# A change to a kernel

A Trainium2 kernel in Tile. Each change is traced through the code before it is run; then its result is given, and at the end why.

## The inputs

From the reference program:

~~~python
D_MODEL = 1024
BATCH = 1
SEQ = 1024
DEPTH = 2
CHUNK = 64
Q_BLOCK = 128
EPS = 1e-6
ROPE_THETA = 10000.0
RET_HEADS = 4
RET_HEAD_DIM = 64
RET_WIDTH = RET_HEADS * RET_HEAD_DIM
MLA_HEADS = 8
MLA_NOPE = 64
MLA_ROPE = 32
MLA_V = 64
MLA_WIDTH = MLA_HEADS * MLA_V
MLA_Q_RANK = 256
MLA_KV_RANK = 128
GLA_HEADS = 4
GLA_DK = 32
GLA_DV = 64
GLA_KWIDTH = GLA_HEADS * GLA_DK
GLA_WIDTH = GLA_HEADS * GLA_DV
GLA_GATE_RANK = 16
GLA_TAU = 16.0
MIX_WIDTH = RET_WIDTH + MLA_WIDTH + GLA_WIDTH
RET_SPLIT = (RET_WIDTH, RET_WIDTH, RET_WIDTH, RET_WIDTH)
MLA_SPLIT = (MLA_Q_RANK, MLA_KV_RANK, MLA_ROPE, MLA_WIDTH)
GLA_SPLIT = (GLA_KWIDTH, GLA_KWIDTH, GLA_WIDTH, GLA_GATE_RANK, GLA_WIDTH)
IN_COLS = sum(RET_SPLIT) + sum(MLA_SPLIT) + sum(GLA_SPLIT)
kernel_name = "hybrid_retention_mla_gla_streaming_block"
_drawn_inputs = setup_inputs
def setup_inputs(seed: int = 0) -> dict:
    key = jax.random.key(seed)
    ks = jax.random.split(key, 16)
    f32 = jnp.float32
    def normal(k, shape, scale):
        return jax.random.normal(k, shape, f32) * scale
    def gain(k, shape):
        return 1.0 + 0.02 * jax.random.normal(k, shape, f32)
    x = normal(ks[0], (BATCH, SEQ, D_MODEL), 1.0)
    c = normal(ks[1], (BATCH, D_MODEL), 1.0)
    offset = jax.random.randint(ks[2], (BATCH, 1), 0, 4096, dtype=jnp.int32)
    positions = offset + jnp.arange(SEQ, dtype=jnp.int32)[None, :]
    norm_w = gain(ks[3], (DEPTH, D_MODEL))
    ada_w = normal(ks[4], (DEPTH, D_MODEL, 3 * D_MODEL), 0.5 * D_MODEL ** -0.5)
    ada_b = normal(ks[5], (DEPTH, 3 * D_MODEL), 0.02)
    w_in = normal(ks[6], (DEPTH, D_MODEL, IN_COLS), D_MODEL ** -0.5)
    mla_q_norm = gain(ks[7], (DEPTH, MLA_Q_RANK))
    w_uq = normal(ks[8], (DEPTH, MLA_Q_RANK, MLA_HEADS * (MLA_NOPE + MLA_ROPE)), MLA_Q_RANK ** -0.5)
    mla_kv_norm = gain(ks[9], (DEPTH, MLA_KV_RANK))
    w_ukv = normal(ks[10], (DEPTH, MLA_KV_RANK, MLA_HEADS * (MLA_NOPE + MLA_V)), MLA_KV_RANK ** -0.5)
    gla_w_g2 = normal(ks[11], (DEPTH, GLA_GATE_RANK, GLA_KWIDTH), GLA_GATE_RANK ** -0.5)
    gla_b_g2 = normal(ks[12], (DEPTH, GLA_KWIDTH), 0.02)
    gla_norm = gain(ks[13], (DEPTH, GLA_DV))
    w_out = normal(ks[14], (DEPTH, MIX_WIDTH, D_MODEL), MIX_WIDTH ** -0.5)
    final_norm = gain(ks[15], (D_MODEL,))
    return {"x": x, "c": c, "positions": positions, "norm_w": norm_w, "ada_w": ada_w,
            "ada_b": ada_b, "w_in": w_in, "mla_q_norm": mla_q_norm, "w_uq": w_uq,
            "mla_kv_norm": mla_kv_norm, "w_ukv": w_ukv, "gla_w_g2": gla_w_g2,
            "gla_b_g2": gla_b_g2, "gla_norm": gla_norm, "w_out": w_out,
            "final_norm": final_norm}
def setup_inputs(seed=0):
    import zlib
    import numpy as np
    out = dict(_drawn_inputs(seed))
    spreads = {}
    factors = {'norm_w': 7.575,
     'ada_b': 2.802,
     'mla_q_norm': 8.0,
     'w_uq': 2.831,
     'mla_kv_norm': 8.0,
     'gla_b_g2': 8.0,
     'gla_norm': 8.0,
     'final_norm': 2.865}
    for name, (base, spread) in spreads.items():
        noise = np.random.default_rng([zlib.crc32(name.encode()), seed]).standard_normal(out[name].shape)
        drawn = base * np.exp(spread * noise) if base else spread * noise
        out[name] = jnp.asarray(drawn.astype(out[name].dtype))
    for name, factor in factors.items():
        out[name] = (out[name] * factor).astype(out[name].dtype)
    return out
~~~

## The kernel

This version passes the check below. Parts that the changes do not touch are left out, as marked.

~~~python
import numpy as np
import concourse.bass as bass
from concourse import mybir
F32 = mybir.dt.float32
F32R = mybir.dt.float32r
I32 = mybir.dt.int32
AF = mybir.ActivationFunctionType
ALU = mybir.AluOpType
AX = mybir.AxisListType
S = 1024
D = 1024
DEPTH = 2
KT = D // 128
EPS = 1e-6
RH, RD = 4, 64
MH, NOPE, ROPE, MV = 8, 64, 32, 64
GH, GDK, GDV = 4, 32, 64
CHUNK = 64
# ... lines 19 to 26 stand in the diff
def _mtiles():
    t = {}
    halves = np.arange(RH)[:, None] * RD + np.arange(32)[None, :]
    for n, o in (("rq", RQ), ("rk", RK)):
# ... lines 31 to 41 left out
    pt = -np.ones(128, np.int64)
# ... lines 43 to 47 left out
MT = _mtiles()
MIDX = {n: i for i, n in enumerate(MT)}
def _constants():
    i = np.arange(128)
    lg = np.log1p(-np.exp2(-5.0 - np.arange(RH)))
    same = (i[:, None] // CHUNK) == (i[None, :] // CHUNK)
# ... lines 54 to 57 left out
    qw = np.stack([np.exp(lg[2 * a + i // 64][:, None] * (i[None, :] + 1.0)) for a in range(2)], 1)
    sg = np.stack([np.exp(lg[2 * a + i // 64] * 128.0) for a in range(2)], 1)
    bd = (i[:, None] // GDK == (np.arange(256)[None, :] // GDV)).astype(np.float64)
    hm = (i[:, None] // GDK == np.arange(GH)[None, :]).astype(np.float64)
# ... lines 62 to 75 stand in the diff
        off[n] = (o, a.shape[1])
        o += a.shape[1]
        cols.append(a.astype(np.float32))
# ... lines 79 to 93 stand in the diff
        cols = MT[n]
        ok = cols >= 0
        wp[:, :, m * 128 + np.nonzero(ok)[0]] = w_in[:, :, cols[ok]]
    A["wi"] = wp.reshape(L, KT, 128, len(MT), 128).transpose(0, 3, 2, 1, 4).reshape(L, len(MT), 128, 1024)
    wv = np.stack([w_in[:, :, RV:RV + 256], w_in[:, :, GV:GV + 256]], 1)
    A["wv"] = wv.reshape(L, 2, 2, 4, 128, 256).transpose(0, 1, 2, 4, 3, 5).reshape(L, 2, 2, 128, 1024)
    A["wo"] = w_out.reshape(L, KT, 128, KT, 128).transpose(0, 3, 2, 1, 4).reshape(L, KT, 128, 1024)
    uq = w_uq.reshape(L, 256, MH, 96)
    uqp = np.concatenate([uq[..., :64].reshape(L, 256, 512), uq[..., 64:80].reshape(L, 256, 128),
                          uq[..., 80:96].reshape(L, 256, 128)], -1)
# ... lines 104 to 111 stand in the diff
    def col(v):
# ... lines 113 to 126 stand in the diff
    def __init__(self, tc, A, dbg=None):
        self.tc, self.nc, self.A = tc, tc.nc, A
        self.dbg = dbg or (lambda *a: None)
        self.n = 0
        self.lab = ""
    def nm(self, b):
        self.n += 1
        return f"{self.lab}{b}_{self.n}"
    def sl(self, shape=(128, 1024), dt=F32, name="s"):
        return self.sp.tile(list(shape), dt, tag="s", name=self.nm(name))
    def pt(self, shape=(128, 512), dt=F32, name="p"):
        return self.pp.tile(list(shape), dt, tag="p", name=self.nm(name))
    def sm(self, shape, name="sm", dt=F32):
        return self.smp.tile(list(shape), dt, tag=f"sm{int(np.prod(shape[1:]))}", name=self.nm(name))
    def ps(self, tag="mm", shape=(128, 512)):
        return self.psp[tag].tile(list(shape), F32, tag=tag, name=self.nm("ps" + tag))
# ... lines 143 to 158 left out
    def cst(self, n):
        o, w = COFF[n]
        return self.c[:, o:o + w]
    def vcol(self, n, i):
        o = VO[n] + i
# ... lines 164 to 195 stand in the diff
        c3 = float(np.float32(two_pi - c1 - c2))
        magic = 12582912.0
# ... lines 198 to 205 stand in the diff
                nc.vector.scalar_tensor_tensor(ang, kk, -cc, ang, ALU.mult, ALU.add)
            nc.vector.tensor_scalar(ang, ang, 3.1415925, -3.1415925, ALU.min, ALU.max)
            s, h, co = self.sl(name="sin"), self.sl(name="hs"), self.sl(name="cos")
            nc.scalar.activation(s, ang, AF.Sin)
# ... lines 210 to 225 left out
    def logsig(self, out, z, t):
        nc = self.nc
        nc.vector.scalar_tensor_tensor(t, z, -1.0, z, ALU.mult, ALU.min)
        nc.scalar.activation(t, t, AF.Exp)
        nc.scalar.activation(t, t, AF.Ln, bias=1.0)
        nc.vector.scalar_tensor_tensor(out, z, 0.0, t, ALU.min, ALU.subtract)
    def silu(self, out, z, t, u, eng=None):
        nc = self.nc
        self.logsig(u, z, t)
        nc.scalar.activation(u, u, AF.Exp)
        (eng or nc.vector).tensor_tensor(out, z, u, ALU.mult)
# ... lines 237 to 241 left out
        nc.scalar.activation(y, y, AF.Exp, scale=-0.5)
# ... lines 243 to 246 left out
    def split(self, hi, lo, src, eng=None):
        nc = self.nc
        nc.scalar.copy(hi, src)
        (eng or nc.gpsimd).tensor_tensor(lo, src, hi.bitcast(F32), ALU.subtract)
    def move(self, out, in_):
# ... lines 252 to 258 stand in the diff
        self.split(hi[:, :w], lo[:, :w], st[:, :w])
        return hi, lo
    def mm3(self, ps, lh, ll, rh, rl, start, stop):
        mm = self.nc.tensor.matmul
# ... lines 263 to 296 stand in the diff
        if k == 0:
            self.ssq = self.pt(name="ssq")
            nc.scalar.activation(self.ssq, xs, AF.Square)
# ... lines 300 to 303 left out
    def rstd_half(self):
        self.lab = "rstd_"
        ps = self.ps()
        self.nc.tensor.matmul(ps, self.ones, self.ssq, start=True, stop=True)
        y, t = self.pt(name="rstd"), self.pt(name="rt")
        self.rstd(y, ps, float(D), t)
        return y
    def make_h(self, l, hf, y):
        self.lab = "mkh_"
# ... lines 313 to 319 stand in the diff
            nc.vector.scalar_tensor_tensor(g[:, 1, :], t, b, g[:, 0, :].bitcast(F32), ALU.add, ALU.subtract)
            self.h[k][hf] = g
    def proj(self, l, name, evict):
        self.lab = f"p{name}_"
        wh, wl = self.load_w(self.A["wi"][l, MIDX[name]])
        for hf in range(2):
            ps = self.ps()
            for k in range(KT):
                g = self.h[k][hf]
                cs = slice(128 * k, 128 * k + 128)
                self.mm3(ps, wh[:, cs], wl[:, cs], g[:, 0, :], g[:, 1, :], k == 0, k == KT - 1)
            evict(hf, ps)
    def proj_copy(self, l, name, scale=1.0, out=None):
        t = out if out is not None else self.sl(name=name)
        def ev(hf, ps):
            self.nc.scalar.activation(t[:, 512 * hf:512 * hf + 512], ps, AF.Copy, scale=scale)
        self.proj(l, name, ev)
        return t
    def proj_v(self, l, j):
        self.lab = "pv_"
        nc = self.nc
        w = [self.load_w(self.A["wv"][l, j, a]) for a in range(2)]
        out = [self.sl((128, 4, 256), name="v") for _ in range(2)]
        for t in range(8):
            ps = self.ps()
            for k in range(KT):
                g = self.h[k][t // 4]
                ts = slice(128 * (t % 4), 128 * (t % 4) + 128)
                cs = slice(256 * (k % 4), 256 * (k % 4) + 256)
                wh, wl = w[k // 4]
                self.mm3(ps[:, :256], g[:, 0, ts], g[:, 1, ts], wh[:, cs], wl[:, cs], k == 0, k == KT - 1)
# ... lines 351 to 359 stand in the diff
        co, si = tab
        a, b = self.sl(name="ra"), self.sl(name="rb")
# ... lines 362 to 378 left out
    def ret_prep(self, l):
# ... lines 380 to 382 left out
        for n in ("rq", "rk"):
# ... lines 384 to 386 left out
            res.append(self.ret_heads(x1, x2))
        return res[0], res[1], v
    def ret_core(self, q, k, v):
        self.lab = "retc_"
# ... lines 391 to 402 stand in the diff
        for i in range(2):
            for a in range(2):
                nc.gpsimd.memset(st[i][a], 0.0)
        out = [self.sl((128, 4, 256), name="ro") for _ in range(2)]
        for t in range(8):
            ts = slice(128 * t, 128 * t + 128)
# ... lines 409 to 417 left out
            o = self.ps()
            for h in range(4):
# ... lines 420 to 427 stand in the diff
                kt = self.ps()
                for a in range(2):
                    nc.tensor.transpose(kt[:, 128 * a:128 * a + 128], k[a][:, ts], self.cst("ident"))
                ks = self.pt((128, 256), name="rks")
# ... lines 432 to 449 left out
    def head_norm(self, o):
        self.lab = "hnorm_"
        nc = self.nc
        for hf in range(2):
            v = o[hf].rearrange("p t (h e) -> p (t h) e", e=64)
            sq = self.sl((128, 16, 64), name="hsq")
            nc.scalar.activation(sq, v, AF.Square)
            ss, y, t = self.sm([128, 16]), self.sm([128, 16]), self.sm([128, 16])
            nc.vector.tensor_reduce(ss, sq, AX.X, ALU.add)
            self.rstd(y, ss, 64.0, t)
            nc.gpsimd.tensor_tensor(v, v, y.unsqueeze(2).to_broadcast([128, 16, 64]), ALU.mult)
    def head_out(self, o, mixed, w=None):
        self.lab = "hout_"
        nc = self.nc
        for hf in range(2):
            for a in range(2):
                ps = self.ps()
                for tt in range(4):
                    nc.tensor.transpose(ps[:, 128 * tt:128 * tt + 128], o[hf][:, tt, 128 * a:128 * a + 128],
                                        self.cst("ident"))
                m = mixed[a][:, 512 * hf:512 * hf + 512]
                if w is None:
                    nc.vector.tensor_tensor(m, ps, m, ALU.mult)
                else:
                    nc.vector.scalar_tensor_tensor(m, ps, w, m, ALU.mult, ALU.mult)
# ... lines 475 to 518 stand in the diff
        mm = nc.tensor.matmul
        out = [self.sl((128, 4, 256), name="go") for _ in range(2)]
        at = [self.pt((128, 4, 128), name="gat") for _ in range(2)]
# ... lines 522 to 527 left out
        for t in range(8):
            ts = slice(128 * t, 128 * t + 128)
# ... lines 530 to 539 left out
            nc.tensor.transpose(kt[:, :128], kl[:, ts], self.cst("ident"))
            ks = self.pt((128, 128), name="gks")
            nc.scalar.copy(ks, kt[:, :128])
            for h in range(4):
                mm(o[:, 64 * h:64 * h + 64], a[:, h, :], vt[:, 64 * h:64 * h + 64], start=(h == 0), stop=False,
                   skip_group_check=True)
            for cc in range(2):
                ch = 2 * t + cc
# ... lines 548 to 553 left out
                mm(u[:, :256], ks[r, :], vt[r, :], start=True, stop=True)
                um = self.gs.tile([128, 256], F32, tag="gum", name=self.nm("gum"), bufs=2)
                nc.vector.tensor_tensor(um, u[:, :256], self.cst("bd"), ALU.mult)
# ... lines 557 to 563 stand in the diff
        return out
    def lat_norm(self, tiles, wname, wi, d):
        self.lab = "latn_"
        nc = self.nc
        res = [[None, None] for _ in tiles]
        for hf in range(2):
            hs = slice(512 * hf, 512 * hf + 512)
            ss = self.pt(name="lss")
            nc.scalar.activation(ss, tiles[0][:, hs], AF.Square)
            if len(tiles) == 2:
                s2 = self.pt(name="lsq")
# ... lines 575 to 587 left out
    def mla_prep(self, l):
        mq = [self.proj_copy(l, f"mq{i}") for i in range(2)]
        mkv = self.proj_copy(l, "mkv")
        ql = self.lat_norm(mq, "qn", 2 * l, 256)
        kvl = self.lat_norm([mkv], "kvn", l, 128)[0]
        return ql, kvl
    def mla_weights(self, l):
        self.uq = [self.load_w(self.A["wuq"][l, a], 768) for a in range(2)]
        self.ukv = self.load_w(self.A["wukv"][l])
    def uq_mtile(self, ql, m, hf, ps):
        wh, wl = self.uq[m // 3]
        for k in range(2):
# ... lines 600 to 606 stand in the diff
        x = [self.sl(name="qx") for _ in range(2)]
        for i in range(2):
            for hf in range(2):
                ps = self.ps()
# ... lines 611 to 621 stand in the diff
        nc.vector.tensor_tensor(a[0:48, :], pt[0:48, :], co[0:48, :], ALU.mult)
        nc.gpsimd.tensor_tensor(b[0:16, :], pt[32:48, :], si[32:48, :], ALU.mult)
        nc.gpsimd.tensor_tensor(b[32:48, :], pt[0:16, :], si[0:16, :], ALU.mult)
        nc.vector.tensor_tensor(a[0:16, :], a[0:16, :], b[0:16, :], ALU.subtract)
        nc.vector.tensor_tensor(a[32:48, :], a[32:48, :], b[32:48, :], ALU.add)
# ... lines 627 to 638 stand in the diff
        self.lab = "mv_"
        nc = self.nc
        wh, wl = self.ukv
        cs = slice(512 + 256 * g, 768 + 256 * g)
        vs = {}
        for pr in range(2):
            for hf in range(2):
                vh = self.sl((128, 4, 192), F32R, "vh")
                vl = self.sl((128, 4, 192), F32R, "vl")
# ... lines 648 to 650 left out
        for t in range(8):
            ps = self.ps()
            gt = kvl[t // 4]
            ts = slice(128 * (t % 4), 128 * (t % 4) + 128)
            self.mm3(ps[:, :256], gt[:, 0, ts], gt[:, 1, ts], wh[:, cs], wl[:, cs], True, True)
            for pr in range(2):
                vh, vl = vs[pr, t // 4]
                src = ps[:, 128 * pr:128 * pr + 128].rearrange("p (a e) -> p a e", a=2)
                hv = vh[:, t % 4, :].rearrange("p (a e) -> p a e", a=3)[:, 0::2, :]
                lv = vl[:, t % 4, :].rearrange("p (a e) -> p a e", a=3)[:, 0::2, :]
# ... lines 661 to 667 stand in the diff
        for n in ("q", "k"):
            for hf in range(2):
                hs = slice(512 * hf, 512 * hf + 512)
                ps = self.ps()
                if n == "q":
                    self.uq_mtile(ql, pr, hf, ps)
                else:
                    g = kvl[hf]
# ... lines 676 to 696 stand in the diff
            n = 128 * (i + 1)
            for j in range((n + 511) // 512):
                w = min(512, n - 512 * j)
                ps = self.ps()
                nc.tensor.matmul(ps[:, :w], st["qh"][0:96, 128 * i:128 * i + 128],
                                 st["kh"][0:96, 512 * j:512 * j + w], start=True, stop=True)
                last = 512 * j + w == n
                c = w - 64 if last else w
                nc.vector.tensor_reduce(mx[:, i, j:j + 1], ps[:, :c], AX.X, ALU.max)
                if last:
                    nc.vector.tensor_reduce(mx[64:128, i, 2:3], ps[64:128, c:w], AX.X, ALU.max)
# ... lines 708 to 723 stand in the diff
        for hf in range(2):
            acc = self.ps("acc")
            nj = 4 * hf + 4
            for j in range(nj):
                q0 = max(128 * j, 512 * hf)
                w = 512 * (hf + 1) - q0
                qs, ks = slice(q0, q0 + w), slice(128 * j, 128 * j + 128)
                s = self.ps("s")
                mm(s[:, :w], st["kh"][0:97, ks], st["qh"][0:97, qs], start=True, stop=False)
                mm(s[:, :w], st["kh"][0:96, ks], st["ql"][0:96, qs], start=False, stop=False)
# ... lines 734 to 787 stand in the diff
        gran = [[None, None] for _ in range(KT)]
# ... lines 789 to 795 stand in the diff
            t = self.sl(name="x")
            nc.sync.dma_start(t, src[k])
            self.x.append(t)
        self.h = [[None, None] for _ in range(KT)]
        for hf in range(2):
            hs = slice(512 * hf, 512 * hf + 512)
            for m in range(KT):
                self.lab = f"wo{hf}_"
                wh, wl = self.load_w(A["wo"][l, m])
                ps = self.ps()
                for i, k in enumerate(order):
# ... lines 807 to 813 stand in the diff
            if l + 1 < DEPTH:
                self.make_h(l + 1, hf, y)
                if hf == 1:
                    for k in range(KT):
                        nc.sync.dma_start(self.xd[k], self.x[k])
            else:
                for k in range(KT):
                    o = self.pt(name="fo")
                    nc.vector.scalar_tensor_tensor(o, self.x[k][:, hs], self.vcol("fin", k), y, ALU.mult, ALU.mult)
# ... lines 823 to 867 stand in the diff
    import concourse.tile as tile
    from concourse.bass_utils import run_bass_kernel_spmd
    arrays = host_layout(**{k: np.asarray(v) for k, v in inputs.items()})
    nc = bacc.Bacc("TRN2", target_bir_lowering=False, num_devices=1)
    A = {n: nc.dram_tensor(n, a.shape, mybir.dt.from_np(a.dtype), kind="ExternalInput").ap()
         for n, a in arrays.items()}
    A["out"] = nc.dram_tensor("out_0_dram", (KT, 128, S), F32, kind="ExternalOutput").ap()
# ... lines 875 to 879 left out
~~~

## The check

Each version is built for the chip and then run in the instruction-level simulator with its race detector on. The run must end, and the outputs must be finite and agree with the reference within bounds. A version can fail by a data race, a semaphore race, a deadlock, NaN or inf, wrong values, a read of memory that it has not written, or a refusal by the build. The simulator fills memory that was never written with NaN and refuses most reads of bytes that still belong to an earlier tile. Tile gives a tile its slot at its first write; tiles of one tag take their slots in the order in which the code first writes them, while other ready work may be reordered; a deadlock over slots is found when the kernel is built.

## Change 1, to the kernel above

~~~diff
--- before.py
+++ after.py
@@ -19,8 +19,8 @@
 ATT_SCALE = float((NOPE + ROPE) ** -0.5)
 NEG = -3.0e38
 TABLES = "natural_log_exp_and_others"
-NS = 34
-NP = 11
+NS = 30
+NP = 16
 RQ, RK, RV, RZ = 0, 256, 512, 768
 MQ, MKV, MKR, MZ = 1024, 1280, 1408, 1440
 GQ, GK, GV, GG, GZ = 1952, 2080, 2208, 2464, 2480
@@ -62,14 +62,12 @@
     inv = np.stack([10000.0 ** (-(i % 32) / 32.0), 10000.0 ** (-(i % 16) / 16.0)], 1)
     parts = {
         "ident": np.eye(128),
-        "nident": -np.eye(128),
         "dec": dec.reshape(128, -1),
         "kw": np.repeat(kw, RD, axis=1),
         "qw": qw.reshape(128, -1),
         "sg": sg,
         "bd": bd,
         "hm": hm,
-        "inv": inv,
     }
     off, o, cols = {}, 0, []
     for n, a in parts.items():
@@ -79,15 +77,14 @@
     past = same & (i[:, None] <= i[None, :])
     fut = same & (i[:, None] > i[None, :])
     msk = np.concatenate([past, fut], 1).astype(np.int32)
-    return np.ascontiguousarray(np.concatenate(cols, 1)), off, np.ascontiguousarray(msk)
-CST, COFF, MSK = _constants()
+    return np.ascontiguousarray(np.concatenate(cols, 1)), off, np.ascontiguousarray(msk), inv.astype(np.float32)
+CST, COFF, MSK, INV = _constants()
 def host_layout(x, c, positions, norm_w, ada_w, ada_b, w_in, mla_q_norm, w_uq, mla_kv_norm,
                 w_ukv, gla_w_g2, gla_b_g2, gla_norm, w_out, final_norm):
     A = {}
     f = np.float32
     L = DEPTH
     A["xT"] = x[0].T.reshape(KT, 128, S)
-    A["cT"] = c[0].reshape(KT, 128).T
     A["pos"] = np.broadcast_to(positions.astype(np.int32, copy=False).reshape(1, S), (128, S))
     wp = np.zeros((L, D, len(MT) * 128), f)
     for n, m in MIDX.items():
@@ -104,8 +101,7 @@
     A["wuq"] = uqp.reshape(L, 2, 128, 2, 3, 128).transpose(0, 3, 2, 4, 1, 5).reshape(L, 2, 128, 768)
     ukv = w_ukv.reshape(L, 128, MH, 128)
     A["wukv"] = np.concatenate([ukv[..., :64].reshape(L, 128, 512), ukv[..., 64:].reshape(L, 128, 512)], -1)
-    A["aw"] = ada_w.reshape(L, KT, 128, 6, 512).transpose(0, 3, 2, 1, 4).reshape(L, 6, 4, 128, 1024) \
-        if False else ada_w.reshape(L, 4, 2, 128, 6, 512).transpose(0, 4, 1, 3, 2, 5).reshape(L, 6, 4, 128, 1024)
+    A["aw"] = ada_w.reshape(L, 4, 2, 128, 6, 512).transpose(0, 4, 1, 3, 2, 5).reshape(L, 6, 4, 128, 1024)
     g2 = np.zeros((L, 128, 128), f)
     g2[:, 64:80] = gla_w_g2
     A["wg2"] = g2
@@ -113,14 +109,15 @@
         return v.reshape(v.shape[0], -1, 128).transpose(2, 0, 1).reshape(128, -1)
     A["vec"] = np.concatenate([
         col(norm_w), col(ada_b), col(mla_q_norm), col(mla_kv_norm), col(gla_b_g2),
-        np.concatenate([gla_norm, gla_norm], 1).T, final_norm.reshape(KT, 128).T], 1)
+        np.concatenate([gla_norm, gla_norm], 1).T, final_norm.reshape(KT, 128).T, INV,
+        c[0].reshape(KT, 128).T], 1)
     A["cst"] = CST
     A["msk"] = MSK
     return {k: np.ascontiguousarray(v) for k, v in A.items()}
 VO = {}
 _o = 0
 for _n, _w in (("normw", DEPTH * 8), ("adab", DEPTH * 24), ("qn", DEPTH * 2), ("kvn", DEPTH),
-               ("gb2", DEPTH), ("gln", DEPTH), ("fin", 8)):
+               ("gb2", DEPTH), ("gln", DEPTH), ("fin", 8), ("inv", 2), ("c", 8)):
     VO[_n] = _o
     _o += _w
 class Builder:
@@ -164,32 +161,30 @@
         return self.vec[:, o:o + 1]
     def setup(self):
         nc, A = self.nc, self.A
+        self.pos_i = self.sl(dt=I32, name="posi")
+        nc.sync.dma_start(self.pos_i, A["pos"])
+        self.vec = self.cp.tile([128, A["vec"].shape[1]], F32, name="vec")
+        nc.sync.dma_start(self.vec, A["vec"])
         self.x = []
         for k in range(KT):
             t = self.sl(name="x")
             nc.sync.dma_start(t, A["xT"][k])
             self.x.append(t)
-        self.vec = self.cp.tile([128, A["vec"].shape[1]], F32, name="vec")
-        nc.scalar.dma_start(self.vec, A["vec"])
-        cT = self.cp.tile([128, KT], F32, name="cT")
-        nc.scalar.dma_start(cT, A["cT"])
         self.c = self.cp.tile([128, CST.shape[1]], F32, name="cst")
-        nc.scalar.dma_start(self.c, A["cst"])
         self.msk = self.cp.tile([128, 256], I32, name="msk")
-        nc.scalar.dma_start(self.msk, A["msk"])
         self.ones = self.cp.tile([128, 128], F32, name="ones")
+        self.reset = self.cp.tile([128, 8, CHUNK], F32, name="reset")
+        nc.gpsimd.memset(self.reset, 1.0)
+        nc.gpsimd.memset(self.reset[:, :, 0:1], 0.0)
         nc.vector.memset(self.ones, 1.0)
-        self.epsb = self.cp.tile([128, 1], F32, name="epsb")
-        nc.vector.memset(self.epsb, EPS)
         self.silc = self.cp.tile([128, KT], F32, name="silc")
-        self.silu(self.silc, cT, self.sm([128, KT]), self.sm([128, KT]))
+        o = VO["c"]
+        self.silu(self.silc, self.vec[:, o:o + KT], self.sm([128, KT]), self.sm([128, KT]))
     def trig(self):
         self.lab = "trig_"
         nc, A = self.nc, self.A
-        pos_i = self.sl(dt=I32, name="posi")
-        nc.scalar.dma_start(pos_i, A["pos"])
         pos = self.sl(name="pos")
-        nc.vector.tensor_copy(pos, pos_i)
+        nc.vector.tensor_copy(pos, self.pos_i)
         two_pi = 2.0 * np.pi
         c1 = 6.28125
         c2 = float(np.float32(np.round((two_pi - c1) * 2 ** 19) / 2 ** 19))
@@ -198,8 +193,7 @@
         self.tab = {}
         for j, n in enumerate(("r", "m")):
             ang, kk = self.sl(name="ang"), self.sl(name="kk")
-            o = COFF["inv"][0]
-            nc.vector.tensor_scalar(ang, pos, self.c[:, o + j:o + j + 1], None, ALU.mult)
+            nc.vector.tensor_scalar(ang, pos, self.vcol("inv", j), None, ALU.mult)
             nc.vector.tensor_scalar(kk, ang, float(1.0 / two_pi), magic, ALU.mult, ALU.add)
             nc.vector.tensor_scalar(kk, kk, magic, None, ALU.subtract)
             for cc in (c1, c2, c3):
@@ -252,7 +246,7 @@
         self.nc.sync.dma_start(out.bitcast(F32), in_.bitcast(F32))
     def load_w(self, ap, w=1024):
         nc = self.nc
-        st = self.wp.tile([128, 1024], F32, tag="wst", name=self.nm("wst"), bufs=2)
+        st = self.wp.tile([128, 1024], F32, tag="wst", name=self.nm("wst"))
         nc.sync.dma_start(st[:, :w], ap)
         hi = self.wp.tile([128, 1024], F32R, tag="wh", name=self.nm("wh"))
         lo = self.wp.tile([128, 1024], F32R, tag="wl", name=self.nm("wl"))
@@ -263,34 +257,31 @@
         mm(ps, lh, rh, start=start, stop=False)
         mm(ps, lh, rl, start=False, stop=False)
         mm(ps, ll, rh, start=False, stop=stop)
-    def ada(self, l, chunks, tag_big=False):
+    def ada(self, l, ch):
+        nc, A = self.nc, self.A
         self.lab = "ada_"
-        nc, A = self.nc, self.A
-        for ch in chunks:
-            acc = self.pt(name="ada")
-            for kp in range(4):
-                if tag_big:
-                    st = self.sl(name="aw")
-                else:
-                    st = self.wp.tile([128, 1024], F32, tag="wst", name=self.nm("aw"), bufs=2)
-                nc.sync.dma_start(st, A["aw"][l, ch, kp])
-                for j in range(2):
-                    k = 2 * kp + j
-                    w = st[:, 512 * j:512 * (j + 1)]
-                    if k == 0:
-                        nc.vector.tensor_scalar(acc, w, self.silc[:, 0:1], None, ALU.mult)
-                    else:
-                        nc.vector.scalar_tensor_tensor(acc, w, self.silc[:, k:k + 1], acc, ALU.mult, ALU.add)
-            ps = self.ps()
-            for j in range(4):
-                nc.tensor.matmul(ps[:, j:j + 1], acc[:, 128 * j:128 * (j + 1)], self.ones[:, 0:1],
-                                 start=True, stop=True)
-            o = VO["adab"] + 24 * l + 4 * ch
-            nc.vector.tensor_tensor(self.mod[l][:, 4 * ch:4 * ch + 4], ps[:, 0:4], self.vec[:, o:o + 4], ALU.add)
-    def ada_fin(self, l):
-        o = VO["normw"] + 8 * l
-        self.nc.vector.scalar_tensor_tensor(self.mod[l][:, 8:16], self.mod[l][:, 8:16], 1.0,
-                                            self.vec[:, o:o + 8], ALU.add, ALU.mult)
+        acc = self.gs.tile([128, 512], F32, tag="ada", name=self.nm("acc"), bufs=1)
+        for k in range(KT):
+            if k % 2 == 0:
+                st = self.wp.tile([128, 1024], F32, tag="wst", name=self.nm("aw"))
+                nc.sync.dma_start(st, A["aw"][l, ch, k // 2])
+            w = st[:, 512 * (k % 2):512 * (k % 2) + 512]
+            if k == 0:
+                nc.vector.tensor_scalar(acc, w, self.silc[:, 0:1], None, ALU.mult)
+            else:
+                nc.vector.scalar_tensor_tensor(acc, w, self.silc[:, k:k + 1], acc, ALU.mult, ALU.add)
+        ps = self.ps()
+        for j in range(4):
+            nc.tensor.matmul(ps[:, j:j + 1], acc[:, 128 * j:128 * (j + 1)], self.ones[:, 0:1],
+                             start=True, stop=True)
+        o = VO["adab"] + 24 * l + 4 * ch
+        m = self.mod[l][ch]
+        nc.vector.tensor_tensor(m, ps[:, 0:4], self.vec[:, o:o + 4], ALU.add)
+        if ch in (2, 3):
+            o = VO["normw"] + 8 * l + 4 * (ch - 2)
+            nc.vector.scalar_tensor_tensor(m, m, 1.0, self.vec[:, o:o + 4], ALU.add, ALU.mult)
+    def modcol(self, l, i):
+        return self.mod[l][i // 4][:, i % 4:i % 4 + 1]
     def sumsq_add(self, k, hf):
         nc = self.nc
         xs = self.x[k][:, 512 * hf:512 * hf + 512]
@@ -313,7 +304,7 @@
         nc = self.nc
         for k in range(KT):
             t = self.pt(name="ht")
-            a, b = self.mod[l][:, 8 + k:9 + k], self.mod[l][:, k:k + 1]
+            a, b = self.modcol(l, 8 + k), self.modcol(l, k)
             nc.vector.scalar_tensor_tensor(t, self.x[k][:, 512 * hf:512 * hf + 512], a, y, ALU.mult, ALU.mult)
             g = self.sl((128, 2, 512), F32R, "h")
             nc.scalar.activation(g[:, 0, :], t, AF.Identity, bias=b)
@@ -351,9 +342,12 @@
             nc.scalar.copy(out[t // 4][:, t % 4, :], ps[:, :256])
         return out
     def proj_silu(self, l, name):
-        z = self.proj_copy(l, name)
-        t, u = self.sl(name="zt"), self.sl(name="zu")
-        self.silu(z, z, t, u, self.nc.gpsimd)
+        z = self.sl(name=name)
+        def ev(hf, ps):
+            v = z[:, 512 * hf:512 * hf + 512]
+            self.nc.scalar.copy(v, ps)
+            self.silu(v, v, self.pt(name="zt"), self.pt(name="zu"), self.nc.gpsimd)
+        self.proj(l, name, ev)
         return z
     def rope(self, x1, x2, tab):
         nc = self.nc
@@ -391,12 +385,6 @@
         nc = self.nc
         mm = nc.tensor.matmul
         qw = self.cst("qw").rearrange("p (a i) -> p a i", a=2)
-        qs = []
-        for a in range(2):
-            t = self.sl((128, 8, 128), name="qs")
-            nc.gpsimd.tensor_tensor(t, q[a].rearrange("p (t i) -> p t i", t=8),
-                                    qw[:, a:a + 1, :].to_broadcast([128, 8, 128]), ALU.mult)
-            qs.append(t)
         dec = self.cst("dec").rearrange("p (h i) -> p h i", h=4)
         st = [[self.cp.tile([128, 128], F32, tag=f"rst{i}{a}", name=self.nm("rst")) for a in range(2)]
               for i in range(2)]
@@ -420,8 +408,11 @@
                 mm(o[:, 64 * h:64 * h + 64], am[:, h, :], vt[:, 64 * h:64 * h + 64],
                    start=(h == 0), stop=(t == 0 and h == 3), skip_group_check=True)
             if t > 0:
+                qs = self.pt((128, 2, 128), name="rqs")
                 for a in range(2):
-                    mm(o[:, 128 * a:128 * a + 128], qs[a][:, t, :], st[t % 2][a], start=False, stop=(a == 1),
+                    nc.gpsimd.tensor_tensor(qs[:, a, :], q[a][:, ts], qw[:, a, :], ALU.mult)
+                for a in range(2):
+                    mm(o[:, 128 * a:128 * a + 128], qs[:, a, :], st[t % 2][a], start=False, stop=(a == 1),
                        skip_group_check=True)
             nc.scalar.copy(out[t // 4][:, t % 4, :], o[:, :256])
             if t < 7:
@@ -475,44 +466,43 @@
     def gla_prep(self, l):
         self.lab = "glap_"
         nc = self.nc
-        v = self.proj_v(l, 1)
-        self.ptile = self.proj_copy(l, "pt")
-        q = self.proj_copy(l, "gq")
-        k = self.proj_copy(l, "gk", scale=float(GDK ** -0.5))
+        q, k = [], []
+        def evict(to, scale):
+            def ev(hf, ps):
+                t = self.pt(name="gqk")
+                nc.scalar.activation(t, ps, AF.Copy, scale=scale)
+                to.append(t)
+            return ev
         wg = self.pt((128, 128), name="wg2")
         nc.sync.dma_start(wg, self.A["wg2"][l])
-        z = self.sl(name="gz")
-        for hf in range(2):
+        self.proj(l, "gq", evict(q, 1.0))
+        self.proj(l, "gk", evict(k, float(GDK ** -0.5)))
+        self.lab = "glap_"
+        qp, qn, kp, kn, kl = [self.sl(name="g" + n) for n in ("qp", "qn", "kp", "kn", "kl")]
+        ea = self.gs.tile([128, 16], F32, tag="gea", name=self.nm("gea"), bufs=1)
+        inv = 1.0 / 16.0
+        for hf in range(2):
+            hs = slice(512 * hf, 512 * hf + 512)
             ps = self.ps()
-            hs = slice(512 * hf, 512 * hf + 512)
             nc.tensor.matmul(ps, wg, self.ptile[:, hs], start=True, stop=True)
-            nc.scalar.activation(z[:, hs], ps, AF.Identity, bias=self.vcol("gb2", l))
-        t = self.sl(name="gt")
-        self.logsig(z, z, t)
-        one = self.sl(name="gone")
-        nc.gpsimd.memset(one, 1.0)
-        nc.gpsimd.memset(one.rearrange("p (c j) -> p c j", j=CHUNK)[:, :, 0:1], 0.0)
-        cum = t
-        nc.vector.tensor_tensor_scan(cum, one, z, 0.0, ALU.mult, ALU.add)
-        self.dbg("cum", cum)
-        c3 = cum.rearrange("p (c j) -> p c j", j=CHUNK)
-        inv = 1.0 / 16.0
-        ep, en, el = one, z, self.sl(name="gel")
-        nc.scalar.activation(ep, cum, AF.Exp, scale=inv)
-        nc.scalar.activation(en, cum, AF.Exp, scale=-inv)
-        nc.vector.tensor_tensor(el.rearrange("p (c j) -> p c j", j=CHUNK),
-                                c3[:, :, CHUNK - 1:CHUNK].to_broadcast([128, 16, CHUNK]), c3, ALU.subtract)
-        nc.scalar.activation(el, el, AF.Exp, scale=inv)
-        ea = self.gs.tile([128, 16], F32, tag="gea", name=self.nm("gea"), bufs=1)
-        nc.scalar.activation(ea, c3[:, :, CHUNK - 1], AF.Exp, scale=inv)
-        kl, kn, kp = el, t, self.sl(name="gkp")
-        nc.gpsimd.tensor_tensor(kl, k, el, ALU.mult)
-        nc.vector.tensor_tensor(kp, k, ep, ALU.mult)
-        nc.vector.tensor_tensor(kn, k, en, ALU.mult)
-        qp, qn = ep, en
-        nc.vector.tensor_tensor(qp, q, ep, ALU.mult)
-        nc.gpsimd.tensor_tensor(qn, q, en, ALU.mult)
-        return qp, qn, kp, kn, kl, ea, v
+            z, cum, el = self.pt(name="gz"), self.pt(name="gt"), self.pt(name="gel")
+            nc.scalar.activation(z, ps, AF.Identity, bias=self.vcol("gb2", l))
+            self.logsig(z, z, cum)
+            nc.vector.tensor_tensor_scan(cum, self.reset.rearrange("p c j -> p (c j)"), z, 0.0, ALU.mult, ALU.add)
+            c3 = cum.rearrange("p (c j) -> p c j", j=CHUNK)
+            nc.vector.tensor_tensor(el.rearrange("p (c j) -> p c j", j=CHUNK),
+                                    c3[:, :, CHUNK - 1:CHUNK].to_broadcast([128, 8, CHUNK]), c3, ALU.subtract)
+            nc.scalar.activation(ea[:, 8 * hf:8 * hf + 8], c3[:, :, CHUNK - 1], AF.Exp, scale=inv)
+            nc.scalar.activation(el, el, AF.Exp, scale=inv)
+            ep, en = z, cum
+            nc.scalar.activation(ep, cum, AF.Exp, scale=inv)
+            nc.scalar.activation(en, cum, AF.Exp, scale=-inv)
+            nc.gpsimd.tensor_tensor(kl[:, hs], k[hf], el, ALU.mult)
+            nc.vector.tensor_tensor(qp[:, hs], q[hf], ep, ALU.mult)
+            nc.vector.tensor_tensor(kn[:, hs], k[hf], en, ALU.mult)
+            nc.vector.tensor_tensor(kp[:, hs], k[hf], ep, ALU.mult)
+            nc.gpsimd.tensor_tensor(qn[:, hs], q[hf], en, ALU.mult)
+        return qp, qn, kp, kn, kl, ea
     def gla_core(self, qp, qn, kp, kn, kl, ea, v):
         self.lab = "glac_"
         nc = self.nc
@@ -557,7 +547,7 @@
                 if ch == 0:
                     s = um
                 else:
-                    s2 = self.gs.tile([128, 256], F32, tag="gst", name=self.nm("gst"), bufs=3)
+                    s2 = self.gs.tile([128, 256], F32, tag="gst", name=self.nm("gst"), bufs=2)
                     nc.vector.scalar_tensor_tensor(s2, s, ea[:, ch:ch + 1], um, ALU.mult, ALU.add)
                     s = s2
             nc.scalar.copy(out[t // 4][:, t % 4, :], o[:, :256])
@@ -600,7 +590,7 @@
             o = (m % 3) * 256 + 128 * k
             g = ql[k][hf]
             self.mm3(ps, wh[:, o:o + 128], wl[:, o:o + 128], g[:, 0, :], g[:, 1, :], k == 0, k == 1)
-    def mla_rope(self, ql):
+    def mla_rope(self, l, ql):
         self.lab = "mrope_"
         nc = self.nc
         tab = self.load_tab("m")
@@ -611,11 +601,11 @@
                 self.uq_mtile(ql, 4 + i, hf, ps)
                 nc.scalar.copy(x[i][:, 512 * hf:512 * hf + 512], ps)
         self.rope(x[0], x[1], tab)
-        self.qr = []
         for i in range(2):
             hi, lo = self.sl(dt=F32R, name="qrh"), self.sl(dt=F32R, name="qrl")
             self.split(hi, lo, x[i])
-            self.qr.append((hi, lo))
+            for j, t in enumerate((hi, lo)):
+                nc.sync.dma_start(self.qr[l][i, j], t.bitcast(F32))
         pt = self.ptile
         co, si = tab
         a, b = self.sl(name="ka"), self.sl(name="kb")
@@ -627,12 +617,15 @@
         hi, lo = self.sl(dt=F32R, name="krh"), self.sl(dt=F32R, name="krl")
         for r in (slice(0, 16), slice(32, 48)):
             self.split(hi[r, :], lo[r, :], a[r, :])
+            for j, t in enumerate((hi, lo)):
+                nc.sync.dma_start(self.kr[l][j, r.start // 2:r.start // 2 + 16], t[r, :].bitcast(F32))
+    def mla_stacks(self, l):
+        nc = self.nc
         self.stk = []
-        for par in range(2):
+        for i in range(3):
             st = {n: self.sl(dt=F32R, name="stk" + n) for n in ("qh", "ql", "kh", "kl")}
-            for n, t in (("kh", hi), ("kl", lo)):
-                self.move(st[n][64:80, :], t[0:16, :])
-                self.move(st[n][80:96, :], t[32:48, :])
+            for j, n in enumerate(("kh", "kl")):
+                nc.sync.dma_start(st[n][64:96, :].bitcast(F32), self.kr[l][j])
             nc.vector.tensor_copy(st["kh"][96:97, :], self.ones[96:97, 0:1].to_broadcast([1, S]))
             self.stk.append(st)
     def mla_v(self, kvl, g):
@@ -661,7 +654,7 @@
                 nc.scalar.copy(hv, src)
                 nc.vector.tensor_tensor(lv, src, hv.bitcast(F32), ALU.subtract)
         return vs
-    def mla_stack(self, ql, kvl, pr):
+    def mla_stack(self, l, ql, kvl, pr):
         self.lab = "mstk_"
         nc = self.nc
         wh, wl = self.ukv
@@ -676,21 +669,21 @@
                     cs = slice(128 * pr, 128 * pr + 128)
                     self.mm3(ps, wh[:, cs], wl[:, cs], g[:, 0, :], g[:, 1, :], True, True)
                 for par in range(2):
-                    st = self.stk[par]
+                    st = self.stk[(2 * pr + par) % 3]
                     src = ps[64 * par:64 * par + 64, :]
                     hi, lo = st[n + "h"][0:64, hs], st[n + "l"][0:64, hs]
                     nc.scalar.copy(hi, src)
                     nc.vector.tensor_tensor(lo, src, hi.bitcast(F32), ALU.subtract)
-        for par in range(2):
-            h = 2 * pr + par
-            st = self.stk[par]
+        for h in (2 * pr, 2 * pr + 1):
+            st = self.stk[h % 3]
             for i in range(2):
                 for j, n in enumerate(("qh", "ql")):
-                    self.move(st[n][64 + 16 * i:80 + 16 * i, :], self.qr[i][j][16 * h:16 * h + 16, :])
-    def mla_max(self, par):
+                    nc.sync.dma_start(st[n][64 + 16 * i:80 + 16 * i, :].bitcast(F32),
+                                      self.qr[l][i, j, 16 * h:16 * h + 16, :])
+    def mla_max(self, h):
         self.lab = "mmax_"
         nc = self.nc
-        st = self.stk[par]
+        st = self.stk[h % 3]
         mx = self.smp.tile([128, 8, 4], F32, tag="mx", name=self.nm("mx"), bufs=2)
         nc.gpsimd.memset(mx, NEG)
         for i in range(8):
@@ -708,16 +701,16 @@
         m8 = self.sm([128, 8])
         nc.vector.tensor_reduce(m8, mx, AX.X, ALU.max)
         ps = self.ps()
-        nc.tensor.matmul(ps[0:8, 0:128], m8, self.cst("nident"), start=True, stop=True)
+        nc.tensor.matmul(ps[0:8, 0:128], m8, self.cst("ident"), start=True, stop=True)
         mr = self.smp.tile([8, 128], F32R, tag="mr", name=self.nm("mr"), bufs=2)
-        nc.scalar.copy(mr, ps[0:8, 0:128])
+        nc.scalar.activation(mr, ps[0:8, 0:128], AF.Copy, scale=-1.0)
         nc.sync.dma_start(st["qh"][96:97, :].bitcast(F32).rearrange("p (a b) -> p a b", a=8),
                           mr.bitcast(F32))
-    def mla_head(self, h, vs, den, num):
+    def mla_head(self, h, vs, mixed):
         self.lab = "mhead_"
         nc = self.nc
         par = h % 2
-        st = self.stk[par]
+        st = self.stk[h % 3]
         mm = nc.tensor.matmul
         nr = slice(64 * par, 64 * par + 64)
         dr = slice(64 - 64 * par, 128 - 64 * par)
@@ -734,54 +727,44 @@
                 mm(s[:, :w], st["kl"][0:96, ks], st["qh"][0:96, qs], start=False, stop=True)
                 p, ph, pl = self.pt(name="pf"), self.pt(dt=F32R, name="ph"), self.pt(dt=F32R, name="pl")
                 if 128 * j >= 512 * hf:
+                    nc.gpsimd.memset(p[64:128, 0:64], 0.0)
                     nc.scalar.activation(p[0:64, 0:64], s[0:64, 0:64], AF.Exp, scale=ATT_SCALE)
                     nc.scalar.activation(p[:, 64:w], s[:, 64:w], AF.Exp, scale=ATT_SCALE)
-                    nc.vector.memset(p[64:128, 0:64], 0.0)
+                    nc.vector.tensor_copy(ph[:, :w], p[:, :w])
+                    nc.gpsimd.tensor_tensor(pl[:, :w], p[:, :w], ph[:, :w].bitcast(F32), ALU.subtract)
                 else:
-                    nc.scalar.activation(p[:, :w], s[:, :w], AF.Exp, scale=ATT_SCALE)
-                nc.vector.tensor_copy(ph[:, :w], p[:, :w])
-                nc.gpsimd.tensor_tensor(pl[:, :w], p[:, :w], ph[:, :w].bitcast(F32), ALU.subtract)
+                    nc.scalar.activation(p, s, AF.Exp, scale=ATT_SCALE)
+                    nc.scalar.activation(ph, s, AF.Exp, scale=ATT_SCALE)
+                    nc.vector.tensor_tensor(pl, p, ph.bitcast(F32), ALU.subtract)
                 vh, vl = vs[(h // 2) % 2, j // 4]
                 c = slice(64 * par, 64 * par + 128)
                 o = acc[:, q0 - 512 * hf:512]
                 mm(o, vh[:, j % 4, c], ph[:, :w], start=(j == 0), stop=False, skip_group_check=True)
-                mm(o, vh[:, j % 4, c], pl[:, :w], start=False, stop=False, skip_group_check=True)
-                mm(o, vl[:, j % 4, c], ph[:, :w], start=False, stop=(j == nj - 1), skip_group_check=True)
-            nc.scalar.copy(den[hf][nr, :], acc[dr, :])
-            nc.scalar.copy(num[hf][nr, :], acc[nr, :])
-    def mla_finish(self, den, num, mixed):
-        self.lab = "mfin_"
-        nc = self.nc
-        for hf in range(2):
-            m = mixed[:, 512 * hf:512 * hf + 512]
-            r = self.pt(name="rec")
-            nc.scalar.activation(r, den[hf], AF.Ln)
+                mm(o, vl[:, j % 4, c], ph[:, :w], start=False, stop=False, skip_group_check=True)
+                mm(o, vh[:, j % 4, c], pl[:, :w], start=False, stop=(j == nj - 1), skip_group_check=True)
+            m = mixed[nr, 512 * hf:512 * hf + 512]
+            r, t = self.pt(name="rec"), self.pt(name="rct")
+            r, t = r[nr, :], t[nr, :]
+            nc.scalar.activation(r, acc[dr, :], AF.Ln)
             nc.scalar.activation(r, r, AF.Exp, scale=-1.0)
-            nc.gpsimd.tensor_tensor(num[hf], num[hf], m, ALU.mult)
-            nc.vector.tensor_tensor(den[hf], den[hf], r, ALU.mult)
-            nc.vector.tensor_scalar(den[hf], den[hf], -1.0, 2.0, ALU.mult, ALU.add)
-            nc.vector.tensor_tensor(den[hf], den[hf], r, ALU.mult)
-            nc.vector.tensor_tensor(m, num[hf], den[hf], ALU.mult)
+            nc.vector.tensor_tensor(t, acc[dr, :], r, ALU.mult)
+            nc.vector.scalar_tensor_tensor(m, acc[nr, :], -1.0, m, ALU.mult, ALU.mult)
+            nc.vector.scalar_tensor_tensor(t, t, 2.0, r, ALU.subtract, ALU.mult)
+            nc.gpsimd.tensor_tensor(m, m, t, ALU.mult)
     def mla(self, l, ql, kvl, mixed):
-        self.mla_weights(l)
-        self.mla_rope(ql)
+        self.mla_stacks(l)
+        self.mla_stack(l, ql, kvl, 0)
+        self.mla_max(0)
         vs = self.mla_v(kvl, 0)
-        self.mla_stack(ql, kvl, 0)
-        self.mla_max(0)
-        for pr in range(4):
-            den = [self.pt(name="den") for _ in range(2)]
-            num = [self.pt(name="num") for _ in range(2)]
-            self.mla_max(1)
-            self.mla_head(2 * pr, vs, den, num)
-            if pr < 3:
-                pass
-            self.mla_head(2 * pr + 1, vs, den, num)
-            self.mla_finish(den, num, mixed[pr])
-            if pr < 3:
-                if pr == 1:
-                    vs = self.mla_v(kvl, 1)
-                self.mla_stack(ql, kvl, pr + 1)
-                self.mla_max(0)
+        self.mla_max(1)
+        for h in range(MH):
+            if h == 4:
+                vs = self.mla_v(kvl, 1)
+            self.mla_head(h, vs, mixed[h // 2])
+            if h % 2 == 0 and h < 6:
+                self.mla_stack(l, ql, kvl, h // 2 + 1)
+            if h + 2 < MH:
+                self.mla_max(h + 2)
     def out_proj(self, l, mixed, src):
         nc, A = self.nc, self.A
         order = [0, 1, 6, 7, 2, 3, 4, 5]
@@ -789,7 +772,13 @@
         for hf in range(2):
             for k in order:
                 g = self.sl((128, 2, 512), F32R, "mx")
-                self.split(g[:, 0, :], g[:, 1, :], mixed[k][:, 512 * hf:512 * hf + 512])
+                src_t = mixed[k]
+                if src_t is None:
+                    src_t = self.pt(name="mxr")
+                    nc.sync.dma_start(src_t, self.md[l][k, :, 512 * hf:512 * hf + 512])
+                else:
+                    src_t = src_t[:, 512 * hf:512 * hf + 512]
+                self.split(g[:, 0, :], g[:, 1, :], src_t)
                 gran[k][hf] = g
         self.x = []
         for k in range(KT):
@@ -807,7 +796,7 @@
                     g = gran[k][hf]
                     cs = slice(128 * k, 128 * k + 128)
                     self.mm3(ps, wh[:, cs], wl[:, cs], g[:, 0, :], g[:, 1, :], i == 0, i == KT - 1)
-                nc.vector.scalar_tensor_tensor(self.x[m][:, hs], ps, self.mod[l][:, 16 + m:17 + m],
+                nc.vector.scalar_tensor_tensor(self.x[m][:, hs], ps, self.modcol(l, 16 + m),
                                                self.x[m][:, hs], ALU.mult, ALU.add)
                 self.sumsq_add(m, hf)
             y = self.rstd_half()
@@ -823,45 +812,55 @@
                     nc.sync.dma_start(A["out"][k, :, hs], o)
     def body(self):
         nc, A = self.nc, self.A
+        dram = lambda shape, n: [self.dp.tile(shape, F32, name=f"{n}{l}") for l in range(DEPTH)]
+        self.mod = [[self.cp.tile([128, 4], F32, name=f"mod{l}{c}") for c in range(6)] for l in range(DEPTH)]
+        self.xd = self.dp.tile([KT, 128, S], F32, name="xd")
+        self.qr = dram([2, 2, 128, S], "qr")
+        self.kr = dram([2, 32, S], "kr")
+        self.md = dram([KT, 128, S], "md")
         self.setup()
-        self.mod = [self.cp.tile([128, 24], F32, name=f"mod{l}") for l in range(DEPTH)]
-        self.xd = self.dp.tile([KT, 128, S], F32, name="xd")
-        self.ada(0, range(4), True)
-        self.ada_fin(0)
+        self.trig()
         self.h = [[None, None] for _ in range(KT)]
         ys = []
         for hf in range(2):
             for k in range(KT):
                 self.sumsq_add(k, hf)
             ys.append(self.rstd_half())
+        for ch in (0, 2, 1, 3):
+            self.ada(0, ch)
+        nc.sync.dma_start(self.c, A["cst"])
+        nc.sync.dma_start(self.msk, A["msk"])
         for hf in range(2):
             self.make_h(0, hf, ys[hf])
-        self.trig()
-        self.dbg("h", self.h)
         for l in range(DEPTH):
             rq, rk, rv = self.ret_prep(l)
+            gv = self.proj_v(l, 1)
+            self.ptile = self.proj_copy(l, "pt")
+            ro = self.ret_core(rq, rk, rv)
             gargs = self.gla_prep(l)
-            ro = self.ret_core(rq, rk, rv)
-            self.dbg(f"ro{l}", ro)
+            self.head_norm(ro)
+            go = self.gla_core(*gargs, gv)
+            ql, kvl = self.mla_prep(l)
             mixed = [None] * 8
             for i in range(2):
                 mixed[i] = self.proj_silu(l, f"rz{i}")
-            go = self.gla_core(*gargs)
-            self.dbg(f"go{l}", go)
+            self.ada(l, 4)
+            self.head_out(ro, mixed[0:2])
+            self.head_norm(go)
             for i in range(2):
                 mixed[6 + i] = self.proj_silu(l, f"gz{i}")
-            self.head_norm(ro)
-            self.head_out(ro, mixed[0:2])
-            self.head_norm(go)
-            ql, kvl = self.mla_prep(l)
+            self.ada(l, 5)
             self.head_out(go, mixed[6:8], self.vcol("gln", l))
+            for k in (0, 1, 6, 7):
+                nc.sync.dma_start(self.md[l][k], mixed[k])
+                mixed[k] = None
+            self.mla_weights(l)
+            self.mla_rope(l, ql)
             for i in range(4):
                 mixed[2 + i] = self.proj_silu(l, f"mz{i}")
-            self.ada(l, range(4, 6))
+                if l + 1 < DEPTH:
+                    self.ada(l + 1, i)
             self.mla(l, ql, kvl, mixed[2:6])
-            if l + 1 < DEPTH:
-                self.ada(l + 1, range(4))
-                self.ada_fin(l + 1)
             self.out_proj(l, mixed, A["xT"] if l == 0 else self.xd)
 def kernel(**inputs):
     import concourse.bacc as bacc
~~~

### Trace

1. The hunks in order.
 - `NS` 34→30, `NP` 11→16.
 - `nident` and `inv` leave `cst`; `inv` and `c` join `vec`.
 - `setup` reorders DMAs and adds `reset`; `trig` reads `vcol("inv", j)`.
 - `load_w`: tag `wst` loses `bufs=2`.
 - `ada` takes one chunk, `mod` becomes [128,4] tiles, `acc` moves to pool `gs`.
 - `proj_silu` works by halves with tag `p`; `ret_core` scales q per t.
 - `gla_prep` works by halves; `gst` 3→2 buffers.
 - `mla_rope` stores to DRAM `qr`, `kr`; `mla_stacks` makes three stacks.
 - `mla_max` negates on ScalarE; `mla_head` absorbs `mla_finish`; `mla` is reordered.
 - `out_proj` reloads `md`; `body` is reordered, with `mla_weights` and `mla_rope` now before the `mz` projections.

2. `vec` columns: 16+48+4+2+2+2+8 = 82, then inv 2, c 8. The `VO` table appends `("inv", 2), ("c", 8)` in that order, so inv starts at 82 and c at 84. `gla_norm` gives DEPTH columns, 2, matching `gln`. `self.vec` is DMAed before `silu` reads it. This closes.

3. Could `cst` or `msk` be read before it is loaded? `nc.sync.dma_start(self.c, A["cst"])` stands before the layer loop, and `ada` uses only `self.ones`. The first printed readers are in `ret_core`, inside that loop. `self.mod` is created before `setup`. For chunks 2 and 3, norm columns 8l+0..3 and 8l+4..7 match `modcol(l, 8 + k)`. This closes.

4. `ada` accumulation: k=0 loads pair 0 and uses columns 0:512; k=1 uses 512:1024 of the same `st`; k=7 uses pair 3. The `A["aw"]` layout keeps pair then column half, so the values are unchanged.

5. `ret_core`: `qs[:, a, :]` is q[a][:, ts] times `qw[:, a, :]`, 128 by 128, the old product for that t. GpSimd reads and writes SBUF only. In `gla_prep`, each half has 8 chunks of 64, `reset` is [128,8,64] with zeros at each chunk start, and a half begins on a chunk boundary. `z` feeds `cum` before `ep` overwrites it; `en` overwrites `cum` after `ep`, `ea` and `el` have read it. This closes.

6. `mla_head` arithmetic: r ≈ 1/den, t = den·r, m = −num·m, t = (t−2)·r, m·t = num·m·(2−den·r)·r. The sign is right. Each VectorE instruction there has one PSUM tensor, as the Trainium skill's PSUM page requires, and the GpSimd product is all SBUF.

7. Three stacks: head h uses stack h%3. After head 0, `mla_stack(..., 1)` rewrites stacks 2 and 0 for heads 2 and 3, while head 1 keeps stack 1. After head 2, pair 2 takes stacks 1 and 2 for heads 4 and 5; head 3 keeps 0. After head 4, pair 3 takes 0 and 1; head 5 keeps 2. No live stack is overwritten.

8. Tag `s` against 30 slots. The 16 `h` tiles live through the last `mz` projection. At `gla_core`: 16 + ptile 1 + ro 2 + five GLA tiles + gv 2 + go 2 = 28. After `mla_prep`: 16+1+2+2+ql 4+kvl 2 = 27, and two `rz` make 29. `mla_rope` peaks near 29. In `mla`: 4 mixed + 6 latents + 12 stack tiles + 8 V tiles = 30. The tag just fits on these counts, the left-out lines apart.

9. Tags `wh` and `wl` next, since weights are now held across other projections. `mla_weights` makes `self.uq` from two `load_w` calls and `self.ukv` from one: three `wh` and three `wl`, each 4 KiB per partition. Their last readers: uq[0] in `uq_mtile` for m=2 (`mla_stack` pair 2), uq[1] for m=3 (pair 3), ukv in the K part of pair 3. All of these are inside `mla`.

10. What runs between? The new `body` has `self.mla_weights(l)`, `self.mla_rope(l, ql)`, then four `proj_silu(l, f"mz{i}")`. Each calls `proj`, whose first line is `wh, wl = self.load_w(...)`. So mz0 needs a fourth `wh` slot while three are held. The old `mla` loaded weights after every projection of the layer, and `ada` there used `wst` only, so the most it held was three.

11. Does the pool give four? Its creation is left out and not in the diff, and `hi`, `lo` name no `bufs`. The passing code bounds it. At least three are needed, since uq[0], uq[1], ukv were live together. At four, taking `NS` and `NP` as the `s` and `p` buffer counts, the old kernel would need, in bytes: `s` 34·4096 = 139264; `p` 11·2048 = 22528; `wst` 8192; `wh`+`wl` 8·4096 = 32768. That is 202752. Adding `cst` 1544·4 = 6176, `msk` 1024, `ones` 512, `rst` 2048, `gum` 2048, `gst` 3072 and `mr` 1024 gives 218656, with smaller tiles still omitted. The Trainium skill's SBUF page gives about 208 KiB usable, 212992 bytes. Four does not fit, so the default is three.

12. Space now, with three: `s` 122880, `p` 32768, three weight tags 9·4096 = 36864, together 192512. Adding `cst` 1414·4 = 5656, `msk` 1024, `ones` 512, `reset` 2048, `vec` 368, `rst` 2048, `gum` 2048, `gst` 2048, `ada` 2048, `mr` 1024, `mx` 256 and `mod` 192 gives 211784, before each tile is padded to a multiple of 32 bytes. With that padding less than 1 KB is left for the small tiles. It is tight, but it does not show a refusal, and it also agrees with three.

13. Could the scheduler run `mla` early to free a slot? The stack tiles are `s` tiles written after `z` of mz0..mz3 in code order, and slots of a tag are granted in that order. `z` of mz0 is first written by `evict`, after matmuls that read mz0's `wh`. So mz0's `wh` waits for uq[0] to be released, that release waits for `mla_stack` pair 2, its stack tiles wait behind `z`, and `z` waits for mz0's `wh`. The cycle closes in layer 0 on every schedule.

14. Weighing: arithmetic, sources and `s` slots trace clean, and the space total is tight without a shown overflow. The fourth weight tile is met first, while the build grants slots. The forecast is a slot deadlock; the residual doubt is the unseen pool line.

Verdict before the run: it deadlocks (chance of passing: 12 in 100).

### Result

The version deadlocked.

~~~text
DeadlockException: Deadlock detected!
Tile mmax_mx_709_3588 (needed by I-3589, InstMemset from kernel.py::688) is waiting for a slot of tag 'mx' of pool 'smp' (bufs=2); all of that tag's slots are held by mmax_mx_603_3166, mmax_mx_635_3299.
Tile pmz0_wh_525_2708 (needed by I-2710, InstTensorCopy from kernel.py::243) is waiting for a slot of tag 'wh' of pool 'wp' (bufs=3); all of that tag's slots are held by hout_wh_497_2614, hout_wh_500_2620, hout_wh_503_2626.
Tile ada_aw_551_2883 (needed by I-2884, InstDMACopy from kernel.py::267) is waiting for a slot of tag 'wst' of pool 'wp' (bufs=3); all of that tag's slots are held by ada_aw_550_2879, pmz0_wst_524_2706, pmz1_wst_540_2804.
Tile ada_acc_549_2878 (needed by I-2881, InstTensorScalarPtr from kernel.py::270) is waiting for a slot of tag 'ada' of pool 'gs' (bufs=1); all of that tag's slots are held by ada_acc_533_2780.
If the tiles on a line above must be live at the same time, raise bufs= for their tag or give some of them another tag.
  line 874, in kernel: with tile.TileContext(nc, schedule_with_timeline_sim=True) as tc:
~~~

## Trying a fix

Steps 9 to 13 found it: `pmz0_wh_525` waits in `wh` (bufs=3) on `hout_wh_497`, `hout_wh_500` and `hout_wh_503`, the `mla_weights` tiles under a stale label. Fetching them after the last `mz` load suffices; `mla_rope` must follow, since it reads `uq`.

~~~diff
--- before.py
+++ after.py
@@ -855,10 +855,10 @@
                 nc.sync.dma_start(self.md[l][k], mixed[k])
                 mixed[k] = None
-            self.mla_weights(l)
-            self.mla_rope(l, ql)
             for i in range(4):
                 mixed[2 + i] = self.proj_silu(l, f"mz{i}")
                 if l + 1 < DEPTH:
                     self.ada(l + 1, i)
+            self.mla_weights(l)
+            self.mla_rope(l, ql)
             self.mla(l, ql, kvl, mixed[2:6])
             self.out_proj(l, mixed, A["xT"] if l == 0 else self.xd)
~~~

No `load_w` stands between `mla_weights` and the last use of its three tiles, so three `wh` slots suffice. Before `mla_rope`, `s` holds 16 `h`, `ptile`, six latents and four `mz` tiles, 27 of 30; the `h` tiles then free without needing the rope. The `mx`, `wst` and `ada` waits look like followers. `mla` still fills all 30 `s` slots, and the rewritten arithmetic has not run, so a hidden fault remains possible. Chance of passing: 83 in 100.

The patched version passed the check.

The run bears out the moved loads as far as the check goes, and it shows that 30 `s` slots suffice in the patched order; it does not test step 8's tile counts one by one. The patched version was not run on a chip. The patch cures the fault for the check. It gives up the early `mla_weights` and `mla_rope`, so they no longer stand among the projections. Loading `self.uq[1]` inside `mla_rope` and again later would keep the rope early; that is untried. The forecast's "No `load_w`" passes over the left-out `load_tab`.

## Why change 1 failed

The rule that decides: a tile keeps its slot until its last use, here its last reader, and slots of a tag go in the code order of first writes, the latter as the check states. So a load that asks for a fourth slot must not stand before those last readers where they cannot run until that load has been served. Here they cannot: the stack tiles that `mla_stack` fills queue in tag `s` behind `z` of mz0, and `z` needs mz0's `wh`.

Before the change `mla_weights` stood inside `mla`, after the `mz` projections of the layer, and nothing printed between it and the last readers loads weights. The other waits in the message are likely consequences of the same block.

On a chip. The build stops while the instructions are being ordered, so no program exists and nothing reaches a chip.

The trace in hindsight. Steps 9, 10 and 13 decided it. The result settles step 11's open point, three slots for `wh`, which that step reached without the left-out pool line, by taking `NS` and `NP` for buffer counts; its sum of 218656 bytes recounts. Step 8 rests partly on left-out lines.

False words, none decisive. Step 3, "uses only `self.ones`": `ada` also reads `self.silc` and `self.vec`. Step 6, "has one PSUM tensor": `scalar_tensor_tensor(t, t, 2.0, r, ...)` has none; at most one is right. Step 10, "`ada` there used `wst` only": it also took `acc` from `self.pt` and a PSUM tile from `self.ps`; it took no `wh`. Step 10 again, "whose first line is": the first line of `proj` sets `self.lab`, and the `load_w` call is the second.

To carry over. When a change makes a tile live longer, count the tiles of its tag still held at each later first write of that tag. If no slot is left there, check whether the last readers of the held tiles wait, by data or by slot order, on anything that needs the new tile.
